# A change to a kernel

A Trainium2 kernel in Tile for eight cores. Each change is traced through the code before it is run; then its result is given, and at the end why.

## The inputs

From the reference program:

~~~python
D_MODEL = 1024
BATCH = 1
SEQ = 512
DEPTH = 2
N_A_LAYERS = DEPTH // 2
N_B_LAYERS = DEPTH - N_A_LAYERS
HEAD_DIM = 64
A_HEADS = D_MODEL // HEAD_DIM
A_WIDTH = A_HEADS * HEAD_DIM
B_WINDOWS = (128, 512, 2048)
B_DILATIONS = (1, 4, 16)
B_GROUPS = len(B_DILATIONS)
B_HEADS_PER_GROUP = D_MODEL // (2 * HEAD_DIM)
B_HEADS = B_GROUPS * B_HEADS_PER_GROUP
B_WIDTH = B_HEADS * HEAD_DIM
B_OUT_WIDTH = B_HEADS_PER_GROUP * HEAD_DIM
BLOCK = 128
NUM_BUCKETS = 32
MAX_DISTANCE = 2048
N_GROUPS = 4
EXPERTS_PER_GROUP = 4
N_EXPERTS = N_GROUPS * EXPERTS_PER_GROUP
TOP_K = 2
D_EXPERT = D_MODEL // 2
EPS = 1e-6
NEG = -1e30
SCALE = HEAD_DIM ** -0.5
kernel_name = "fox_dilated_yoco_hmoe"
_drawn_inputs = setup_float32
def setup_float32(seed: int = 0) -> dict:
    key = jax.random.key(0)
    ks = jax.random.split(key, 24)
    f32 = jnp.float32
    def nrm(k, shape, scale):
        return scale * jax.random.normal(k, shape, f32)
    def gain(k, shape):
        return 1.0 + 0.05 * jax.random.normal(k, shape, f32)
    res = (2 * DEPTH) ** -0.5
    return {
        "x": jax.random.normal(ks[0], (BATCH, SEQ, D_MODEL), f32),
        "a_norm": gain(ks[1], (N_A_LAYERS, D_MODEL)),
        "a_w_in": nrm(ks[2], (N_A_LAYERS, D_MODEL, 3 * A_WIDTH + A_HEADS), D_MODEL ** -0.5),
        "a_b_f": 2.0 + 0.5 * jax.random.normal(ks[3], (N_A_LAYERS, A_HEADS), f32),
        "a_q_gain": gain(ks[4], (N_A_LAYERS, HEAD_DIM)),
        "a_k_gain": gain(ks[5], (N_A_LAYERS, HEAD_DIM)),
        "a_w_out": nrm(ks[6], (N_A_LAYERS, A_WIDTH, D_MODEL), A_WIDTH ** -0.5 * res),
        "kv_norm": gain(ks[7], (D_MODEL,)),
        "kv_w": nrm(ks[8], (D_MODEL, 2 * B_WIDTH), D_MODEL ** -0.5),
        "kv_k_gain": gain(ks[9], (HEAD_DIM,)),
        "rel_bias": nrm(ks[10], (NUM_BUCKETS, B_HEADS), 0.5),
        "b_norm": gain(ks[11], (N_B_LAYERS, D_MODEL)),
        "b_w_q": nrm(ks[12], (N_B_LAYERS, D_MODEL, B_WIDTH), D_MODEL ** -0.5),
        "b_q_gain": gain(ks[13], (N_B_LAYERS, HEAD_DIM)),
        "b_w_out": nrm(ks[14], (N_B_LAYERS, B_OUT_WIDTH, D_MODEL), B_OUT_WIDTH ** -0.5 * res),
        "ffn_norm": gain(ks[15], (DEPTH, D_MODEL)),
        "moe_w_group": nrm(ks[16], (DEPTH, D_MODEL, N_GROUPS), D_MODEL ** -0.5),
        "moe_b_group": nrm(ks[17], (DEPTH, N_GROUPS), 0.01),
        "moe_w_expert": nrm(ks[18], (DEPTH, D_MODEL, N_EXPERTS), D_MODEL ** -0.5),
        "moe_b_expert": nrm(ks[19], (DEPTH, N_EXPERTS), 0.01),
        "moe_w_gate": nrm(ks[20], (DEPTH, N_EXPERTS, D_MODEL, D_EXPERT), D_MODEL ** -0.5),
        "moe_w_up": nrm(ks[21], (DEPTH, N_EXPERTS, D_MODEL, D_EXPERT), D_MODEL ** -0.5),
        "moe_w_down": nrm(ks[22], (DEPTH, N_EXPERTS, D_EXPERT, D_MODEL), D_EXPERT ** -0.5 * res),
    }
def setup_float32(seed=0):
    import zlib
    import numpy as np
    out = dict(_drawn_inputs(seed))
    spreads = {}
    factors = {'a_q_gain': 4.479,
     'a_k_gain': 3.84,
     'kv_norm': 6.537,
     'kv_k_gain': 8.0,
     'b_norm': 7.496,
     'b_q_gain': 8.0,
     'moe_b_group': 6.325,
     'moe_b_expert': 7.592}
    for name, (base, spread) in spreads.items():
        noise = np.random.default_rng([zlib.crc32(name.encode()), seed]).standard_normal(out[name].shape)
        drawn = base * np.exp(spread * noise) if base else spread * noise
        out[name] = __import__('jax').numpy.asarray(drawn.astype(out[name].dtype))
    for name, factor in factors.items():
        out[name] = (out[name] * factor).astype(out[name].dtype)
    return out
def setup_inputs():
    return {k: jnp.asarray(v).astype(jnp.bfloat16) for k, v in setup_float32(0).items()}
~~~

## The kernel

This version passes the check below. Parts that the changes do not touch are left out, as marked.

~~~python
import math
from contextlib import ExitStack
import numpy as np
import ml_dtypes
from concourse import mybir, bass
from concourse.kernels.custom_comms.mesh import tile_mesh_einops_device
F32 = mybir.dt.float32
F16 = mybir.dt.float16
BF = mybir.dt.bfloat16
ACT = mybir.ActivationFunctionType
OP = mybir.AluOpType
AX = mybir.AxisListType
G8 = [list(range(8))]
S = 512
D = 1024
EPS = 1e-6
NEG = -1e30
CAP = 96
BROW = {"0q": (0, 384, 0, False), "0k": (384, 384, 0, True), "1q": (768, 256, 1, False),
        "1k": (1024, 256, 1, True), "2q": (1280, 256, 2, False), "2k": (1536, 256, 2, True)}
BL = 1792
def input_shard_spec():
    e8 = (None, ("core_a", "core_b", "hbm"), None, None)
    return {"moe_w_gate": e8, "moe_w_up": e8, "moe_w_down": e8}
def _bucket(dist):
    d = np.maximum(dist, 16).astype(np.float32)
    large = 16 + (np.log(d / np.float32(16)) / np.float32(math.log(2048 / 16)) * np.float32(16)).astype(np.int32)
    large = np.minimum(large, 31)
    return np.where(dist < 16, dist, large)
def _consts():
# ... lines 31 to 39 left out
    cb = np.concatenate([blk, mask, mask.T, tri, ones], axis=1).astype(bf)
    iota = np.tile(r[None, :].astype(np.float32), (128, 1))
    oh = np.zeros((33, BL), np.float32)
    def rows(o, n, g, delta):
        step = (1, 4, 4)[g]
        ok = (delta >= 0) & ((delta <= 128) if g < 2 else (delta % 4 == 0))
        bk = np.where(ok, _bucket(np.maximum(delta, 0) * step), 32)
        oh[bk, o + np.arange(n)] = 1.0
    for name, (o, n, g, up) in BROW.items():
        m = np.arange(n)
        rows(o, n, g, m - 127 if up else n - 129 - m if g == 0 else 127 - m)
    qr = np.tile(np.array([-64.0, -1.0, 0.0])[:, None], (1, 2 * S)).astype(np.float16)
    return dict(idb=idn.astype(bf), idh=idn.astype(np.float16), cb=cb, iota=iota.astype(np.float16), oh=oh.astype(bf),
                cf=np.concatenate([tri_in, pair], axis=1), qr=qr)
def kernel(tc, ins, outs):
    nc = tc.nc
    pid = nc.partition_id()
    cd = {k: nc.inline_tensor(a, name="k_" + k) for k, a in _consts().items()}
    x_d = ins["x"][0]
    SYNC = mybir.DependencyInfo(mybir.DependencyClass.Sync, mybir.DependencyReason.DATA)
    def after(d, *ups):
        for u in ups:
            tc.add_manual_dep(d.ins, u.ins.name, SYNC, reason="pace")
        return d
    with ExitStack() as es:
        sb = es.enter_context(tc.sbuf_pool(name="sb", bufs=1))
        wk = es.enter_context(tc.sbuf_pool(name="wk", bufs=2))
        ps = es.enter_context(tc.psum_pool(name="ps", bufs=1))
        dr = es.enter_context(tc.tile_pool(name="dr", bufs=1, space=bass.MemoryType.DRAM))
        def mmt(shape, dt=F32, name="mm"):
            return ps.tile(shape, dt, tag="mm", bufs=5, name=name)
        def tpt(shape, dt, name="tp"):
            return ps.tile(shape, dt, tag="tp", bufs=2, name=name)
        def act_t(shape, dt=F32, name="ac"):
            return ps.tile(shape, dt, tag="ac", bufs=1, name=name)
        V, A, T, P_, SP = nc.vector, nc.scalar, nc.tensor, nc.gpsimd, nc.sync
        ET = mybir.EngineType
        inorder = {ET.PE, ET.Activation, ET.DVE}
        A.preload_act_table_set("natural_log_exp_and_others")
        xt = sb.tile([128, 4, D], BF, tag="p8", name="xt")
        for t in range(4):
            SP.dma_start(out=xt[:, t], in_=x_d[t * 128:(t + 1) * 128, :])
        anb = sb.tile([128, D], BF, name="anb")
        A.dma_start(out=anb[:], in_=ins["a_norm"][0].partition_broadcast(128))
        identt = sb.tile([128, 128], F16, name="identt")
        ident = identt[:]
        A.dma_start(out=identt[:], in_=cd["idh"][:, :])
        wa = sb.tile([128, 8, 386], BF, name="wa")
        win = ins["a_w_in"][0].rearrange("(k p) e -> p k e", p=128)
        SP.dma_start(out=wa[:, :, 384:386], in_=win[:, :, bass.ds(pid * 2 + 3072, 2)])
        for j in (2, 1, 0):
            SP.dma_start(out=wa[:, :, j * 128:(j + 1) * 128], in_=win[:, :, bass.ds(pid * 128 + j * 1024, 128)])
        idbt = sb.tile([128, 128], BF, name="idbt")
        identb = idbt[:]
        A.dma_start(out=idbt[:], in_=cd["idb"][:, :])
        nrm = sb.tile([20, 128], BF, name="nrm")
        cb = sb.tile([128, 640], BF, name="cb")
        cf = sb.tile([128, 256], F32, name="cf")
        def bcast(src, n, name):
            t = sb.tile([128, n], BF, name=name)
            P_.dma_start(out=t[:], in_=src.partition_broadcast(128))
            return t
        bfb = bcast(ins["a_b_f"][0, bass.ds(pid * 2, 2)], 2, "bfb")
        for i, src in enumerate((ins["a_q_gain"][0], ins["a_k_gain"][0], ins["b_q_gain"][0], ins["kv_k_gain"][:])):
            A.dma_start(out=nrm[16 + i:17 + i, :].rearrange("o (a d) -> o a d", a=2), in_=src.unsqueeze(0).unsqueeze(0).to_broadcast([1, 2, 64]))
        A.dma_start(out=nrm[0:8, :], in_=ins["kv_norm"][:].rearrange("(k p) -> k p", p=128))
        A.dma_start(out=nrm[8:16, :], in_=ins["b_norm"][0].rearrange("(k p) -> k p", p=128))
        A.dma_start(out=cb[:], in_=cd["cb"][:, :])
        A.dma_start(out=cf[:], in_=cd["cf"][:, :])
        blkb, maskb, maskT, trib, onesb = (cb[:, i * 128:(i + 1) * 128] for i in range(5))
        tri_f, pair = cf[:, 0:128], cf[:, 128:256]
        qa = sb.tile([67, 2, S], F16, name="qa")
        ka = sb.tile([67, 2, S], F16, name="ka")
        A.dma_start(out=qa[64:67].rearrange("p h s -> p (h s)"), in_=cd["qr"][:, :])
        iotat = sb.tile([128, 128], F16, name="iotat")
        iota = iotat[:]
        P_.dma_start(out=iotat[:], in_=cd["iota"][:, :])
        rel = sb.tile([33, 3], BF, name="rel")
        P_.memset(rel[32:33, :], NEG)
        P_.dma_start(out=rel[0:32, :].unsqueeze(2), in_=ins["rel_bias"].rearrange("b (g h) -> b g h", g=3)[:, :, bass.ds(pid, 1)])
        oh = sb.tile([33, BL], BF, tag="hB", name="oh")
        P_.dma_start(out=oh[:], in_=cd["oh"][:, :])
        xloc = sb.tile([128, 512], BF, name="xloc")
# ... lines 123 to 125 left out
        for l in range(2):
            t = sb.tile([128, 512], BF, name=f"fng{l}")
# ... lines 128 to 130 left out
            t = sb.tile([64, 20], BF, name=f"rb{l}")
# ... lines 132 to 134 left out
            t = sb.tile([128, 8, 20], BF, name=f"wr{l}")
            wr.append(t)
        def load_wr(l):
            SP.dma_start(out=wr[l][:, :, 0:4], in_=ins["moe_w_group"][l].rearrange("(k p) e -> p k e", p=128))
            SP.dma_start(out=wr[l][:, :, 4:20], in_=ins["moe_w_expert"][l].rearrange("(k p) e -> p k e", p=128))
        load_wr(0)
        wao = sb.tile([128, 8, D], BF, tag="r16", name="wao")
        SP.dma_start(out=wao[:], in_=ins["a_w_out"][0].rearrange("(k p) e -> p k e", p=128))
        W = {}
        def load_w(l, nm, e, *ups):
            src = ins["moe_w_" + nm]
            n = 4 if nm == "down" else 8
            t = sb.tile([128, n, D if nm == "down" else 512], BF, tag=f"w_{nm}{e}", name=f"w_{nm}{l}{e}")
            after(SP.dma_start(out=t[:], in_=src[l, e].rearrange("(k p) f -> p k f", p=128)), *ups)
            W[l, nm, e] = t
        load_w(0, "gate", 0)
        load_w(0, "up", 0)
        load_w(0, "gate", 1)
        load_w(0, "up", 1)
        epsb = sb.tile([128, 1], F32, name="epsb")
        P_.memset(epsb[:], EPS)
        ones64 = sb.tile([128, 64], F16, name="ones64")
        P_.memset(ones64[:], 1.0)
        onesf = sb.tile([128, 128], F32, name="onesf")
        P_.memset(onesf[:], 1.0)
        cumx = sb.tile([128, 4, 2, 3], F16, name="cumx")
        P_.memset(cumx[:], 1.0)
        nmx = sb.tile([128, 4, 2, 3], F16, name="nmx")
        P_.memset(nmx[:], -1.0)
        P_.memset(nmx[:, :, :, 0:1], -64.0)
        def lnexp_rsqrt(out, in_, scale, tmp):
            A.activation(tmp, in_, ACT.Ln, bias=epsb[0:in_.shape[0], :], scale=scale)
            A.activation(out, tmp, ACT.Exp, scale=-0.5)
        oT = sb.tile([128, 8, 64], F16, name="oT")
        ng = sb.tile([128, 20], F32, name="ng")
        xT = sb.tile([128, 8, S], F16, tag="x8", name="xT")
        ssx = sb.tile([128, 4], F32, name="ssx")
        rx = sb.tile([128, 4], F32, name="rx")
        v = sb.tile([128, 4, 128], F16, name="v")
        def norm_rows(pp, half, name):
            cs = slice(half * 256, half * 256 + 256)
            sq = wk.tile([128, 256], BF, tag="sq", name=name + "sq")
            A.activation(sq[:], pp[:, cs], ACT.Square)
            ssp = mmt([128, 256], F32, name + "ss")
            T.matmul(ssp[:], blkb, sq[:], start=True, stop=True)
            rk = wk.tile([128, 256], F32, tag="rk", name=name + "rk")
            lnexp_rsqrt(rk[:], ssp[:], 1.0 / 64, rk[:])
            return rk
        with tc.manual_schedule(engines=inorder):
            pv = mmt([128, 4, 128], F32, "pv")
            fp = act_t([128, 4, 2], F32, "fp")
            xns = []
            for t in range(4):
                junk = wk.tile([128, D], BF, tag="junk", bufs=1, name="junk")
                if t % 2:
                    V.scalar_tensor_tensor(junk[:], xt[:, t], 1.0, xt[:, t], OP.mult, OP.mult, accum_out=ssx[:, t:t + 1])
                else:
                    A.activation(junk[:], xt[:, t], ACT.Square, accum_out=ssx[:, t:t + 1])
                lnexp_rsqrt(rx[:, t:t + 1], ssx[:, t:t + 1], 1.0 / D, rx[:, t:t + 1])
                xn = wk.tile([128, D], F16, tag="xn16", name="xn16")
                V.scalar_tensor_tensor(xn[:], xt[:, t], rx[:, t:t + 1], anb[:], OP.mult, OP.mult)
                tp = tpt([128, 8, 128], F16, "xtp")
                for k in range(8):
                    T.transpose(tp[:, k], xn[:, k * 128:(k + 1) * 128], ident)
                A.copy(xT[:, :, t * 128:(t + 1) * 128], tp[:])
# ... lines 200 to 204 left out
            zf = sb.tile([128, 4, 2], F32, name="zf")
            V.tensor_tensor(zf[:], fp[:], bfb[:].unsqueeze(1).to_broadcast([128, 4, 2]), OP.add)
            zflat = zf[:].rearrange("p t h -> p (t h)")
            za = sb.tile([128, 8], F32, name="za")
            V.scalar_tensor_tensor(za[:], zflat, -1.0, zflat, OP.mult, OP.min)
            ze = sb.tile([128, 8], F32, name="ze")
            A.activation(ze[:], za[:], ACT.Exp)
            A.activation(ze[:], ze[:], ACT.Ln, bias=1.0)
            lf = sb.tile([128, 4, 2], F32, name="lf")
            V.scalar_tensor_tensor(lf[:].rearrange("p t h -> p (t h)"), zflat, 0.0, ze[:], OP.min, OP.subtract)
            A.copy(v[:], pv[:])
# ... lines 216 to 218 left out
            cp = act_t([128, 4, 2], F32, "cp")
# ... lines 220 to 224 left out
            rks = [norm_rows(pk, 0, "k0")]
            for k in range(8):
                T.matmul(pq[:], wa[:, k, 0:128], xT[:, k], start=(k == 0), stop=(k == 7))
                if k == 2:
                    rks.append(norm_rows(pk, 1, "k1"))
# ... lines 230 to 233 left out
            for half in range(2):
                cs = slice(half * 256, half * 256 + 256)
                for h in range(2):
                    hp = slice(h * 64, (h + 1) * 64)
                    V.tensor_tensor(ka[0:64, h, cs], pk[hp, cs], rks[half][hp, :], OP.mult)
            A.copy(ka[64:67], kc[:])
            ng_ps = act_t([128, 20], BF, "ng_ps")
            T.transpose(ng_ps[:], nrm[:], identb[0:20, 0:20])
            V.tensor_copy(ng[:], ng_ps[:])
            gq = sb.tile([128, 2], F32, name="gq")
            V.scalar_tensor_tensor(gq[:, 0:1], ng[:, 16:17], 0.125, ng[:, 17:18], OP.mult, OP.mult)
            V.scalar_tensor_tensor(gq[:, 1:2], ng[:, 18:19], 0.125, ng[:, 19:20], OP.mult, OP.mult)
            rqs = [norm_rows(pq, half, f"q{half}") for half in range(2)]
            for half in range(2):
                cs = slice(half * 256, half * 256 + 256)
                for h in range(2):
                    hp = slice(h * 64, (h + 1) * 64)
                    V.scalar_tensor_tensor(qa[0:64, h, cs], pq[hp, cs], gq[hp, 0:1], rqs[half][hp, :], OP.mult, OP.mult)
            pTs = {}
            def s_max(t):
                N = (t + 1) * 128
                ts = slice(t * 128, N)
                for h in range(2):
                    sc = mmt([128, N], F32, "sc")
                    T.matmul(sc[:], qa[0:66, h, ts], ka[0:66, h, 0:N], start=True, stop=False)
                    T.matmul(sc[:, ts], ident, maskb, start=False, stop=True)
                    V.tensor_reduce(nmx[:, t, h, 2:3], sc[:], AX.X, OP.max, negate=True)
            def s_row(t):
                nt = tpt([3, 2, 128], F16, "nt")
                for h in range(2):
                    T.transpose(nt[:, h], nmx[:, t, h], ident)
                V.tensor_copy(qa[64:67, :, t * 128:(t + 1) * 128], nt[:])
            def s_exp(t):
                ts = slice(t * 128, (t + 1) * 128)
                for h in range(2):
                    st = mmt([128, t + 1, 128], F32, "st")
                    for b in range(t + 1):
                        T.matmul(st[:, b], ka[:, h, b * 128:(b + 1) * 128], qa[:, h, ts], start=True, stop=(b < t))
                    T.matmul(st[:, t], ident, maskT, start=False, stop=True)
                    pT = wk.tile([128, 4, 128], F16, tag=f"pT{h}", name="pT")
                    A.activation(pT[:, 0:t + 1], st[:], ACT.Exp)
                    pTs[t, h] = pT
            def s_pv(t):
                po = mmt([128, 2, 128], F32, "po")
                for o in range(2):
                    for b in range(t + 1):
                        for h in range(2):
                            hp = slice(h * 64, (h + 1) * 64)
                            T.matmul(po[hp, o], ones64[:] if o else v[:, b, hp], pTs[t, h][:, b], start=(b == 0), stop=(b == t))
                rd = wk.tile([128, 128], F32, name="rd")
                V.reciprocal(rd[:], po[:, 1])
                V.tensor_tensor(oT[:, 2 * t:2 * t + 2, :].rearrange("p a b -> p (a b)"), po[:, 0], rd[:], OP.mult)
            s_max(0)
            s_max(1)
            s_row(0)
            s_exp(0)
            s_max(2)
            s_row(1)
            s_exp(1)
            s_pv(0)
            s_max(3)
            s_row(2)
            s_exp(2)
            s_pv(1)
            s_row(3)
            s_exp(3)
            s_pv(2)
            s_pv(3)
        def gather(out, in_, pat, **kw):
            tile_mesh_einops_device(tc, out, in_, repeat=pat, replica_groups=G8, **kw)
        def a2a(out, in_, pat, **kw):
            tile_mesh_einops_device(tc, out, in_, rearrange=pat, replica_groups=G8, **kw)
        oR = sb.tile([128, 8, 64], F16, name="oR")
        a2a(oR[:], oT[:], "R p S f -> S p R f")
        brow = sb.tile([128, BL], BF, tag="hA", name="brow")
        bias = {}
        def build_bias():
            relb = sb.tile([33, 3, 128], BF, name="relb")
            V.tensor_copy(relb[:], rel[:].unsqueeze(2).to_broadcast([33, 3, 128]))
            for g, (o, n) in enumerate(((0, 768), (768, 512), (1280, 512))):
                for i, c0 in enumerate(range(o, o + n, n // 2)):
                    pp = mmt([128, n // 2], F32, "bb")
                    T.matmul(pp[:], relb[:, g], oh[:, c0:c0 + n // 2], start=True, stop=True)
                    (V.tensor_copy if i else A.copy)(brow[:, c0:c0 + n // 2], pp[:])
            bscr = dr.tile([128, BL], BF, name="bscr")
            SP.dma_start(out=bscr[:], in_=brow[:])
            bs = bscr[:]
            for nm, (o, n, g, up) in BROW.items():
                t = sb.tile([128, n - 128], BF, name="bias" + nm)
                SP.dma_start(out=t[:], in_=bass.AP(bs.tensor, bs.offset + o + 127, [[BL - 1, 128], [1, n - 128]]))
                bias[nm] = t
        def out_proj(lhs, w, n, res, h):
            pp = mmt([128, 512], F32, "opj")
            first = None
            for r in range(8):
                for hf in range(2):
                    i = T.matmul(pp[hf * 64:(hf + 1) * 64, :], lhs[:, r], w[:, r, hf * 512:(hf + 1) * 512], start=(r == 0), stop=(r == 7))
                    first = first or i
            V.tensor_tensor(h[:], res[:], pp[:], OP.add)
            return first
        def rstd_of(h):
            ss = wk.tile([128, 1], F32, name="ss")
            junk = wk.tile([128, D], BF, tag="junk", bufs=1, name="junk2")
            A.activation(junk[:, 0:512], h[:], ACT.Square, accum_out=ss[:])
            sp = act_t([128, 1], F32, "ssp")
            T.matmul(sp[:], pair, ss[:], start=True, stop=True)
            rs = wk.tile([128, 1], F32, name="rs")
            lnexp_rsqrt(rs[:], sp[:], 1.0 / D, rs[:])
            return rs
        h1 = sb.tile([128, 512], F32, name="h1")
        first_op = out_proj(oR, wao, 8, xloc, h1)
        def moe(l, h, hout):
            marks = {}
            u = sb.tile([128, 512], F16, tag="t_u", name=f"u{l}")
# ... lines 348 to 352 left out
            uT = sb.tile([128, 4, 128], F16, tag="t_uT", name=f"uT{l}")
# ... lines 354 to 357 left out
            xn = sb.tile([128, 512], F16, tag="t_xn", name=f"xn{l}")
            V.scalar_tensor_tensor(xn[:], h[:], rs[:], fng[l][:], OP.mult, OP.mult)
            xg = sb.tile([128, 8, 512], F16, tag="x8", name=f"xg{l}")
            gather(xg[:], xn[:], "R (q p) c -> S (R p) q c", sizes={"q": 8})
            L = wk.tile([64, 20], F32, name="L")
            V.scalar_tensor_tensor(L[:], lp[:], rs[0:64, :], rbias[l][:], OP.mult, OP.add)
            ngm = wk.tile([64, 1], F32, name="ngm")
            V.tensor_reduce(ngm[:], L[:, 0:4], AX.X, OP.max, negate=True)
            eg = wk.tile([64, 4], F32, name="eg")
            gs = wk.tile([64, 1], F32, name="gs")
            A.activation(eg[:], L[:, 0:4], ACT.Exp, bias=ngm[:], accum_out=gs[:])
            gm = wk.tile([64, 4], F32, name="gm")
            V.tensor_scalar(gm[:], L[:, 0:4], ngm[:], 0.0, OP.add, OP.is_lt)
            el = wk.tile([64, 4, 4], F32, name="el")
            V.scalar_tensor_tensor(el[:], gm[:].unsqueeze(2).to_broadcast([64, 4, 4]), NEG, L[:, 4:20].rearrange("p (g e) -> p g e", g=4), OP.mult, OP.add)
            m8 = wk.tile([64, 8], F32, name="m8")
            elf = el[:].rearrange("p g e -> p (g e)")
            V.max(m8[:], elf)
            nm1 = wk.tile([64, 1], F32, name="nm1")
            V.tensor_scalar(nm1[:], m8[:, 0:1], -1.0, None, OP.mult)
            ee = wk.tile([64, 16], F32, name="ee")
            A.activation(ee[:], elf, ACT.Exp, bias=nm1[:])
            gu = wk.tile([64, 16], F32, name="gu")
            dn = wk.tile([64, 1], F32, name="dn")
# ... lines 382 to 384 left out
            Gt = sb.tile([64, 16], F32, tag="t_Gt", name=f"Gt{l}")
            V.tensor_scalar(Gt[:], gu[:], dn[:], None, OP.mult)
            Ga = sb.tile([128, 4, 16], F32, tag="t_Ga", name=f"Ga{l}")
            gather(Ga[:], Gt[:], "R (t p) c -> S (R p) t c", sizes={"t": 4})
            m = sb.tile([128, 4, 2], BF, tag="t_m", name=f"m{l}")
            marks["g"] = V.tensor_scalar(m[:], Ga[:, :, bass.ds(pid * 2, 2)], 0.0, None, OP.is_gt)
            g16 = sb.tile([128, 4, 2], F16, tag="t_g16", name=f"g16{l}")
# ... lines 392 to 396 left out
            pm = sb.tile([128, 4, 2], F32, tag="t_pm", name=f"pm{l}")
            V.tensor_scalar(pm[:], m[:], -1000.0, 1000.0, OP.mult, OP.add)
            V.tensor_tensor(pm[:], pm[:], pos[:], OP.add)
            P = sb.tile([128, 4, 2, CAP], F16, tag="t_P", name=f"P{l}")
# ... lines 401 to 403 left out
            xs = sb.tile([128, 8, 2 * CAP], F16, tag="t_xs", name=f"xs{l}")
# ... lines 405 to 412 left out
            PT = sb.tile([CAP, 2, S], F16, tag="t_PT", name=f"PT{l}")
            gsl = sb.tile([CAP, 2], F32, tag="t_gsl", name=f"gsl{l}")
            for e in range(2):
# ... lines 416 to 421 left out
                sg = wk.tile([128, 4, CAP], F32, name="sg")
                A.activation(sg[:], pg[:], ACT.Silu)
                hid = wk.tile([128, 4, CAP], BF, name="hid")
# ... lines 425 to 434 left out
            y = sb.tile([CAP, 2, D], BF, tag="t_y", name=f"y{l}")
            A.preload_act_table_set("natural_log_exp_and_others")
# ... lines 437 to 445 left out
            part = sb.tile([128, 8, 512], BF, tag="p8", name=f"part{l}")
            rc = sb.tile([128, 8, 512], BF, tag="r8", name=f"rc{l}")
# ... lines 448 to 465 left out
        h2 = sb.tile([128, 512], F32, name="h2")
        wkv = sb.tile([128, 8, 576], BF, name="wkv")
        wbo = sb.tile([64, 8, D], BF, tag="r16", name="wbo")
        load_w(0, "down", 0, first_op)
# ... lines 470 to 477 left out
        wkf = wkv[:].bitcast(F16)
        for k in range(8):
            for o, n in ((0, 3), (64, 3), (384, 3)):
                c = 8 + k if o == 0 else k
# ... lines 482 to 486 left out
        after(SP.dma_start(out=wbo[:], in_=ins["b_w_out"][0].rearrange("(k p) e -> p k e", p=64)), mk["g"])
        load_wr(1)
        qc = sb.tile([65, 3, S], F16, name="qc")
        kc2 = sb.tile([65, 3, S], F16, name="kc2")
        P_.memset(kc2[64:65], 1.0)
        v0 = sb.tile([128, 4, 128], F16, name="v0")
        v12 = sb.tile([128, 4, 2, 128], F16, name="v12")
        P_.memset(v0[:], 1.0)
        P_.memset(v12[:], 1.0)
        mT = sb.tile([64, 8, 64], F16, name="mT")
        nm0 = sb.tile([128, 4], F16, name="nm0")
        nm12 = sb.tile([128, 2, 4], F16, name="nm12")
        rs = rstd_of(h2)
        hs16 = sb.tile([128, 512], F16, name="hs16")
        V.tensor_scalar(hs16[:], h2[:], rs[:], None, OP.mult)
        tp = tpt([128, 4, 128], F16, "hstp")
        for k in range(4):
            T.transpose(tp[:, k], hs16[:, k * 128:(k + 1) * 128], ident)
        hsT = sb.tile([128, 2, 4, 64], F16, name="hsT")
        V.tensor_copy(hsT[:], tp[:].rearrange("p k (h f) -> p h k f", h=2))
        xall = sb.tile([128, 8, 512], F16, tag="x8", name="xall")
        gather(xall[:], hsT[:].rearrange("p h k f -> p (h k) f"), "R p k f -> S p k (R f)")
        cmark = {}
        def perm(ap):
            return ap.rearrange("p (j r) -> p r j", r=4)
        with tc.manual_schedule(engines=inorder):
            pqks = {}
            def projC(g):
                pp = mmt([128, S], F32, "pqk")
                for k in range(8):
                    rhs = xall[:, k] if g == 0 else perm(xall[:, k])
                    cmark[g] = T.matmul(pp[:], wkf[:, k, g * 128:(g + 1) * 128], rhs, start=(k == 0), stop=(k == 7))
                pqks[g] = pp
            def normC(g):
                pp = pqks[g]
                for half in range(2):
                    cs = slice(half * 256, half * 256 + 256)
                    rk = norm_rows(pp, half, f"c{half}")
                    V.scalar_tensor_tensor(qc[0:64, g, cs], pp[0:64, cs], gq[0:64, 1:2], rk[0:64, :], OP.mult, OP.mult)
                    V.tensor_tensor(kc2[0:64, g, cs], pp[64:128, cs], rk[64:128, :], OP.mult)
            def s12(g):
                sc = mmt([128, 4, 128], F32, "sc12")
                for r in range(4):
                    rs_ = slice(r * 128, (r + 1) * 128)
                    T.matmul(sc[:, r], qc[0:64, g, rs_], kc2[0:64, g, rs_], start=(r == 0), stop=False)
                T.matmul(sc[:], ident, bias[f"{g}q"][:].unsqueeze(1).to_broadcast([128, 4, 128]), start=False, stop=True)
                V.tensor_reduce(nm12[:, g - 1, :], sc[:], AX.X, OP.max, negate=True)
            def s0():
                for ts in ((0, 1), (2, 3)):
                    sc = mmt([128, 2, 256], F32, "sc0")
                    for t in ts:
                        o = 0 if t else 128
                        T.matmul(sc[:, t % 2, o:256], qc[0:64, 0, t * 128:(t + 1) * 128], kc2[0:64, 0, max(t - 1, 0) * 128:(t + 1) * 128], start=(t % 2 == 0), stop=False)
                        T.matmul(sc[:, t % 2, o:256], ident, bias["0q"][:, o:256], start=False, stop=(t % 2 == 1))
                    if ts[0] == 0:
                        V.tensor_reduce(nm0[:, 0:1], sc[:, 0, 128:256], AX.X, OP.max, negate=True)
                        V.tensor_reduce(nm0[:, 1:2], sc[:, 1], AX.X, OP.max, negate=True)
                    else:
                        V.tensor_reduce(nm0[:, 2:4], sc[:], AX.X, OP.max, negate=True)
            projC(1)
            projC(2)
            normC(1)
            projC(0)
            normC(2)
            s12(1)
            pv0 = act_t([128, 4, 64], F32, "pv0")
            for t in range(4):
                for k in range(8):
                    T.matmul(pv0[:, t], xall[:, k, t * 128:(t + 1) * 128], wkf[:, k, 384:448], start=(k == 0), stop=(k == 7))
            normC(0)
            s12(2)
            A.copy(v0[:, :, 0:64], pv0[:])
            pv12 = act_t([128, 4, 128], F32, "pv12")
            for r in range(2):
                for k in range(8):
                    T.matmul(pv12[:, r], perm(xall[:, k])[:, r], wkf[:, k, 448:576], start=(k == 0), stop=(k == 7))
            s0()
            V.tensor_tensor(nm12[:, 0], nm12[:, 0], nm12[:, 1], OP.min)
            for r in range(2, 4):
                for k in range(8):
                    T.matmul(pv12[:, r], perm(xall[:, k])[:, r], wkf[:, k, 448:576], start=(k == 0), stop=(k == 7))
# ... lines 568 to 573 left out
            r12 = sb.tile([1, S], F16, name="r12")
# ... lines 575 to 580 left out
            for g in (1, 2):
# ... lines 582 to 586 left out
                ex[g] = wk.tile([128, 4, 128], F16, tag="ex12", name="ex12")
                A.activation(ex[g][:], st[:], ACT.Exp)
            for b0 in (0, 2):
# ... lines 590 to 594 left out
                e = wk.tile([128, 512], F16, tag="ex0", name="ex0")
# ... lines 596 to 604 left out
            rd = sb.tile([64, S], F32, name="rdc")
            V.reciprocal(rd[:], po[64:128, :])
# ... lines 607 to 610 left out
        mR = sb.tile([64, 8, 64], F16, name="mR")
        a2a(mR[:], mT[:], "R p S f -> S p R f")
        h3 = sb.tile([128, 512], F32, name="h3")
        out_proj(mR, wbo, 8, h2, h3)
        h4 = sb.tile([128, 512], BF, name="h4")
        moe(1, h3, h4)
        fin = sb.tile([128, 8, 512], BF, name="fin")
# ... lines 618 to 623 left out
~~~

## The check

Each version is built for the chip and then run in the instruction-level simulator with its race detector on. The run must end, and the outputs must be finite and agree with the reference within bounds. A version can fail by a data race, a semaphore race, a deadlock, NaN or inf, wrong values, a read of memory that it has not written, or a refusal by the build. The simulator fills memory that was never written with NaN and refuses most reads of bytes that still belong to an earlier tile. Tile gives a tile its slot at its first write; tiles of one tag take their slots in the order in which the code first writes them, while other ready work may be reordered; a deadlock over slots is found when the kernel is built.

## Change 1, to the kernel above

~~~diff
--- before.py
+++ after.py
@@ -77,40 +77,52 @@
         inorder = {ET.PE, ET.Activation, ET.DVE}
         A.preload_act_table_set("natural_log_exp_and_others")
         xt = sb.tile([128, 4, D], BF, tag="p8", name="xt")
+        nrm = sb.tile([28, 128], BF, name="nrm")
+        idbt = sb.tile([128, 128], BF, name="idbt")
+        identb = idbt[:]
+        SP.dma_start(out=idbt[:], in_=cd["idb"][:, :])
+        SP.dma_start(out=nrm[0:8, :], in_=ins["a_norm"][0].rearrange("(k p) -> k p", p=128))
         for t in range(4):
             SP.dma_start(out=xt[:, t], in_=x_d[t * 128:(t + 1) * 128, :])
-        anb = sb.tile([128, D], BF, name="anb")
-        A.dma_start(out=anb[:], in_=ins["a_norm"][0].partition_broadcast(128))
-        identt = sb.tile([128, 128], F16, name="identt")
-        ident = identt[:]
-        A.dma_start(out=identt[:], in_=cd["idh"][:, :])
         wa = sb.tile([128, 8, 386], BF, name="wa")
         win = ins["a_w_in"][0].rearrange("(k p) e -> p k e", p=128)
+        cb = sb.tile([128, 640], BF, name="cb")
+        cf = sb.tile([128, 256], F32, name="cf")
         SP.dma_start(out=wa[:, :, 384:386], in_=win[:, :, bass.ds(pid * 2 + 3072, 2)])
         for j in (2, 1, 0):
             SP.dma_start(out=wa[:, :, j * 128:(j + 1) * 128], in_=win[:, :, bass.ds(pid * 128 + j * 1024, 128)])
-        idbt = sb.tile([128, 128], BF, name="idbt")
-        identb = idbt[:]
-        A.dma_start(out=idbt[:], in_=cd["idb"][:, :])
-        nrm = sb.tile([20, 128], BF, name="nrm")
-        cb = sb.tile([128, 640], BF, name="cb")
-        cf = sb.tile([128, 256], F32, name="cf")
+            if j == 2:
+                SP.dma_start(out=cf[:], in_=cd["cf"][:, :])
+            if j == 1:
+                SP.dma_start(out=cb[:], in_=cd["cb"][:, :])
+        identt = sb.tile([128, 128], F16, name="identt")
+        ident = identt[:]
+        SP.dma_start(out=identt[:], in_=cd["idh"][:, :])
         def bcast(src, n, name):
             t = sb.tile([128, n], BF, name=name)
             P_.dma_start(out=t[:], in_=src.partition_broadcast(128))
             return t
+        epsb = sb.tile([128, 1], F32, name="epsb")
+        P_.memset(epsb[:], EPS)
+        onesf = sb.tile([128, 128], F32, name="onesf")
+        P_.memset(onesf[:], 1.0)
         bfb = bcast(ins["a_b_f"][0, bass.ds(pid * 2, 2)], 2, "bfb")
+        ones64 = sb.tile([128, 64], F16, name="ones64")
+        P_.memset(ones64[:], 1.0)
+        cumx = sb.tile([128, 4, 2, 3], F16, name="cumx")
+        P_.memset(cumx[:], 1.0)
+        nmx = sb.tile([128, 4, 2, 3], F16, name="nmx")
+        P_.memset(nmx[:], -1.0)
+        P_.memset(nmx[:, :, :, 0:1], -64.0)
         for i, src in enumerate((ins["a_q_gain"][0], ins["a_k_gain"][0], ins["b_q_gain"][0], ins["kv_k_gain"][:])):
-            A.dma_start(out=nrm[16 + i:17 + i, :].rearrange("o (a d) -> o a d", a=2), in_=src.unsqueeze(0).unsqueeze(0).to_broadcast([1, 2, 64]))
-        A.dma_start(out=nrm[0:8, :], in_=ins["kv_norm"][:].rearrange("(k p) -> k p", p=128))
-        A.dma_start(out=nrm[8:16, :], in_=ins["b_norm"][0].rearrange("(k p) -> k p", p=128))
-        A.dma_start(out=cb[:], in_=cd["cb"][:, :])
-        A.dma_start(out=cf[:], in_=cd["cf"][:, :])
+            P_.dma_start(out=nrm[24 + i:25 + i, :].rearrange("o (a d) -> o a d", a=2), in_=src.unsqueeze(0).unsqueeze(0).to_broadcast([1, 2, 64]))
+        P_.dma_start(out=nrm[8:16, :], in_=ins["kv_norm"][:].rearrange("(k p) -> k p", p=128))
+        P_.dma_start(out=nrm[16:24, :], in_=ins["b_norm"][0].rearrange("(k p) -> k p", p=128))
         blkb, maskb, maskT, trib, onesb = (cb[:, i * 128:(i + 1) * 128] for i in range(5))
         tri_f, pair = cf[:, 0:128], cf[:, 128:256]
         qa = sb.tile([67, 2, S], F16, name="qa")
         ka = sb.tile([67, 2, S], F16, name="ka")
-        A.dma_start(out=qa[64:67].rearrange("p h s -> p (h s)"), in_=cd["qr"][:, :])
+        P_.dma_start(out=qa[64:67].rearrange("p h s -> p (h s)"), in_=cd["qr"][:, :])
         iotat = sb.tile([128, 128], F16, name="iotat")
         iota = iotat[:]
         P_.dma_start(out=iotat[:], in_=cd["iota"][:, :])
@@ -147,63 +159,70 @@
             t = sb.tile([128, n, D if nm == "down" else 512], BF, tag=f"w_{nm}{e}", name=f"w_{nm}{l}{e}")
             after(SP.dma_start(out=t[:], in_=src[l, e].rearrange("(k p) f -> p k f", p=128)), *ups)
             W[l, nm, e] = t
-        load_w(0, "gate", 0)
-        load_w(0, "up", 0)
-        load_w(0, "gate", 1)
-        load_w(0, "up", 1)
-        epsb = sb.tile([128, 1], F32, name="epsb")
-        P_.memset(epsb[:], EPS)
-        ones64 = sb.tile([128, 64], F16, name="ones64")
-        P_.memset(ones64[:], 1.0)
-        onesf = sb.tile([128, 128], F32, name="onesf")
-        P_.memset(onesf[:], 1.0)
-        cumx = sb.tile([128, 4, 2, 3], F16, name="cumx")
-        P_.memset(cumx[:], 1.0)
-        nmx = sb.tile([128, 4, 2, 3], F16, name="nmx")
-        P_.memset(nmx[:], -1.0)
-        P_.memset(nmx[:, :, :, 0:1], -64.0)
+        for e in range(2):
+            for nm in ("gate", "up"):
+                load_w(0, nm, e)
+        load_w(0, "down", 0)
         def lnexp_rsqrt(out, in_, scale, tmp):
             A.activation(tmp, in_, ACT.Ln, bias=epsb[0:in_.shape[0], :], scale=scale)
             A.activation(out, tmp, ACT.Exp, scale=-0.5)
         oT = sb.tile([128, 8, 64], F16, name="oT")
-        ng = sb.tile([128, 20], F32, name="ng")
+        ng = sb.tile([128, 28], F32, name="ng")
         xT = sb.tile([128, 8, S], F16, tag="x8", name="xT")
         ssx = sb.tile([128, 4], F32, name="ssx")
         rx = sb.tile([128, 4], F32, name="rx")
+        ec = sb.tile([128, 4], F32, name="ec")
+        dg = sb.tile([128, 4, 128], BF, name="dg")
         v = sb.tile([128, 4, 128], F16, name="v")
-        def norm_rows(pp, half, name):
+        gq = sb.tile([128, 2], F32, name="gq")
+        def row_sq(pp, name):
+            sq = wk.tile([128, S], BF, tag="sq", name=name + "sq")
+            A.activation(sq[:], pp[:], ACT.Square)
+            return sq
+        def row_sum(sq, extra, name):
+            ssp = tpt([128, S], F32, name + "ss")
+            if extra is not None:
+                T.matmul(ssp[:], onesb, extra, start=True, stop=False)
+            T.matmul(ssp[:], blkb, sq[:], start=extra is None, stop=True)
+            return ssp
+        def row_rs(ssp, half, eps, name):
             cs = slice(half * 256, half * 256 + 256)
-            sq = wk.tile([128, 256], BF, tag="sq", name=name + "sq")
-            A.activation(sq[:], pp[:, cs], ACT.Square)
-            ssp = mmt([128, 256], F32, name + "ss")
-            T.matmul(ssp[:], blkb, sq[:], start=True, stop=True)
-            rk = wk.tile([128, 256], F32, tag="rk", name=name + "rk")
-            lnexp_rsqrt(rk[:], ssp[:], 1.0 / 64, rk[:])
+            rk = wk.tile([128, 256], F32, tag="rk", bufs=4, name=name + "rk")
+            A.activation(rk[:], ssp[:, cs], ACT.Ln, bias=epsb[:] if eps else 0.0, scale=1.0 / 64)
+            A.activation(rk[:], rk[:], ACT.Exp, scale=-0.5)
             return rk
+        def halves():
+            for half in range(2):
+                yield half, slice(half * 256, half * 256 + 256)
+        def dummy(n, rhs):
+            if n:
+                pp = tpt([128, S], F32, "warm")
+                for i in range(n):
+                    T.matmul(pp[:], ident, rhs, start=True, stop=True)
         with tc.manual_schedule(engines=inorder):
+            ng_ps = act_t([128, 28], BF, "ng_ps")
+            T.transpose(ng_ps[:, 0:8], nrm[0:8, :], identb[0:8, 0:8])
+            V.tensor_copy(ng[:, 0:8], ng_ps[:, 0:8])
+            for t in range(4):
+                tp = tpt([128, 8, 128], BF, "xtp")
+                for k in range(8):
+                    T.transpose(tp[:, k], xt[:, t, k * 128:(k + 1) * 128], identb)
+                V.tensor_tensor(xT[:, :, t * 128:(t + 1) * 128], tp[:], ng[:, 0:8].unsqueeze(2).to_broadcast([128, 8, 128]), OP.mult)
+                junk = wk.tile([128, D], BF, tag="junk", bufs=1, name="junk")
+                A.activation(junk[:], xt[:, t], ACT.Square, accum_out=ssx[:, t:t + 1])
+            lnexp_rsqrt(rx[:], ssx[:], 1.0 / D, rx[:])
+            V.tensor_scalar(ec[:], ssx[:], 64 * EPS / D, 64 * EPS * EPS, OP.mult, OP.add)
+            V.tensor_tensor(dg[:], identb.unsqueeze(1).to_broadcast([128, 4, 128]), ec[:].unsqueeze(2).to_broadcast([128, 4, 128]), OP.mult)
             pv = mmt([128, 4, 128], F32, "pv")
             fp = act_t([128, 4, 2], F32, "fp")
-            xns = []
-            for t in range(4):
-                junk = wk.tile([128, D], BF, tag="junk", bufs=1, name="junk")
-                if t % 2:
-                    V.scalar_tensor_tensor(junk[:], xt[:, t], 1.0, xt[:, t], OP.mult, OP.mult, accum_out=ssx[:, t:t + 1])
-                else:
-                    A.activation(junk[:], xt[:, t], ACT.Square, accum_out=ssx[:, t:t + 1])
-                lnexp_rsqrt(rx[:, t:t + 1], ssx[:, t:t + 1], 1.0 / D, rx[:, t:t + 1])
-                xn = wk.tile([128, D], F16, tag="xn16", name="xn16")
-                V.scalar_tensor_tensor(xn[:], xt[:, t], rx[:, t:t + 1], anb[:], OP.mult, OP.mult)
-                tp = tpt([128, 8, 128], F16, "xtp")
-                for k in range(8):
-                    T.transpose(tp[:, k], xn[:, k * 128:(k + 1) * 128], ident)
-                A.copy(xT[:, :, t * 128:(t + 1) * 128], tp[:])
             for t in range(4):
                 for k in range(8):
                     T.matmul(fp[:, t], xT[:, k, t * 128:(t + 1) * 128], wa[:, k, 384:386], start=(k == 0), stop=(k == 7))
                 for k in range(8):
                     T.matmul(pv[:, t], xT[:, k, t * 128:(t + 1) * 128], wa[:, k, 256:384], start=(k == 0), stop=(k == 7))
             zf = sb.tile([128, 4, 2], F32, name="zf")
-            V.tensor_tensor(zf[:], fp[:], bfb[:].unsqueeze(1).to_broadcast([128, 4, 2]), OP.add)
+            V.tensor_tensor(zf[:], fp[:], rx[:].unsqueeze(2).to_broadcast([128, 4, 2]), OP.mult)
+            V.tensor_tensor(zf[:], zf[:], bfb[:].unsqueeze(1).to_broadcast([128, 4, 2]), OP.add)
             zflat = zf[:].rearrange("p t h -> p (t h)")
             za = sb.tile([128, 8], F32, name="za")
             V.scalar_tensor_tensor(za[:], zflat, -1.0, zflat, OP.mult, OP.min)
@@ -212,43 +231,47 @@
             A.activation(ze[:], ze[:], ACT.Ln, bias=1.0)
             lf = sb.tile([128, 4, 2], F32, name="lf")
             V.scalar_tensor_tensor(lf[:].rearrange("p t h -> p (t h)"), zflat, 0.0, ze[:], OP.min, OP.subtract)
-            A.copy(v[:], pv[:])
+            for t in range(4):
+                V.tensor_scalar(v[:, t], pv[:, t], rx[:, t:t + 1], None, OP.mult)
             pk, pq = mmt([128, S], F32, "pk"), mmt([128, S], F32, "pq")
             for k in range(8):
                 T.matmul(pk[:], wa[:, k, 128:256], xT[:, k], start=(k == 0), stop=(k == 7))
+            sqk = row_sq(pk, "k")
+            for k in range(3):
+                T.matmul(pq[:], wa[:, k, 0:128], xT[:, k], start=(k == 0), stop=False)
+            ssk = row_sum(sqk, dg[:].rearrange("p t c -> p (t c)"), "k")
+            rk = {}
+            for half, cs in halves():
+                rk[half] = row_rs(ssk, half, False, "k")
             cp = act_t([128, 4, 2], F32, "cp")
             for t in range(4):
                 for w in range(t + 1):
                     T.matmul(cp[:, t], tri_f if w == t else onesf[:], lf[:, w], start=(w == 0), stop=(w == t))
             V.tensor_scalar(cumx[:, :, :, 0], cp[:], 1.0 / 64, None, OP.mult)
             V.scalar_tensor_tensor(cumx[:, :, :, 1], cumx[:, :, :, 0], -64.0, cp[:], OP.mult, OP.add)
-            rks = [norm_rows(pk, 0, "k0")]
-            for k in range(8):
-                T.matmul(pq[:], wa[:, k, 0:128], xT[:, k], start=(k == 0), stop=(k == 7))
-                if k == 2:
-                    rks.append(norm_rows(pk, 1, "k1"))
+            for k in range(3, 8):
+                T.matmul(pq[:], wa[:, k, 0:128], xT[:, k], start=False, stop=(k == 7))
+            sqq = row_sq(pq, "q")
             kc = tpt([3, 2, S], F16, "kc")
             for h in range(2):
                 for t in range(4):
                     T.transpose(kc[:, h, t * 128:(t + 1) * 128], cumx[:, t, h], ident)
-            for half in range(2):
-                cs = slice(half * 256, half * 256 + 256)
+            T.transpose(ng_ps[:], nrm[:], identb[0:28, 0:28])
+            V.tensor_copy(ng[:, 8:28], ng_ps[:, 8:28])
+            V.scalar_tensor_tensor(gq[:, 0:1], ng[:, 24:25], 0.125, ng[:, 25:26], OP.mult, OP.mult)
+            V.scalar_tensor_tensor(gq[:, 1:2], ng[:, 26:27], 0.125, ng[:, 27:28], OP.mult, OP.mult)
+            ssq = row_sum(sqq, dg[:].rearrange("p t c -> p (t c)"), "q")
+            rq = {}
+            for half, cs in halves():
                 for h in range(2):
                     hp = slice(h * 64, (h + 1) * 64)
-                    V.tensor_tensor(ka[0:64, h, cs], pk[hp, cs], rks[half][hp, :], OP.mult)
-            A.copy(ka[64:67], kc[:])
-            ng_ps = act_t([128, 20], BF, "ng_ps")
-            T.transpose(ng_ps[:], nrm[:], identb[0:20, 0:20])
-            V.tensor_copy(ng[:], ng_ps[:])
-            gq = sb.tile([128, 2], F32, name="gq")
-            V.scalar_tensor_tensor(gq[:, 0:1], ng[:, 16:17], 0.125, ng[:, 17:18], OP.mult, OP.mult)
-            V.scalar_tensor_tensor(gq[:, 1:2], ng[:, 18:19], 0.125, ng[:, 19:20], OP.mult, OP.mult)
-            rqs = [norm_rows(pq, half, f"q{half}") for half in range(2)]
-            for half in range(2):
-                cs = slice(half * 256, half * 256 + 256)
+                    V.tensor_tensor(ka[0:64, h, cs], pk[hp, cs], rk[half][hp, :], OP.mult)
+                rq[half] = row_rs(ssq, half, False, "q")
+                A.copy(ka[64:67, half], kc[:, half])
+            for half, cs in halves():
                 for h in range(2):
                     hp = slice(h * 64, (h + 1) * 64)
-                    V.scalar_tensor_tensor(qa[0:64, h, cs], pq[hp, cs], gq[hp, 0:1], rqs[half][hp, :], OP.mult, OP.mult)
+                    V.scalar_tensor_tensor(qa[0:64, h, cs], pq[hp, cs], gq[hp, 0:1], rq[half][hp, :], OP.mult, OP.mult)
             pTs = {}
             def s_max(t):
                 N = (t + 1) * 128
@@ -274,28 +297,29 @@
                     A.activation(pT[:, 0:t + 1], st[:], ACT.Exp)
                     pTs[t, h] = pT
             def s_pv(t):
-                po = mmt([128, 2, 128], F32, "po")
-                for o in range(2):
+                po = act_t([128, 2, 128], F32, "po")
+                for o in (1, 0):
                     for b in range(t + 1):
                         for h in range(2):
                             hp = slice(h * 64, (h + 1) * 64)
                             T.matmul(po[hp, o], ones64[:] if o else v[:, b, hp], pTs[t, h][:, b], start=(b == 0), stop=(b == t))
                 rd = wk.tile([128, 128], F32, name="rd")
-                V.reciprocal(rd[:], po[:, 1])
+                A.activation(rd[:], po[:, 1], ACT.Ln)
+                A.activation(rd[:], rd[:], ACT.Exp, scale=-1.0)
                 V.tensor_tensor(oT[:, 2 * t:2 * t + 2, :].rearrange("p a b -> p (a b)"), po[:, 0], rd[:], OP.mult)
             s_max(0)
             s_max(1)
+            s_max(2)
             s_row(0)
+            s_max(3)
+            s_row(1)
             s_exp(0)
-            s_max(2)
-            s_row(1)
+            s_row(2)
             s_exp(1)
             s_pv(0)
-            s_max(3)
-            s_row(2)
+            s_row(3)
             s_exp(2)
             s_pv(1)
-            s_row(3)
             s_exp(3)
             s_pv(2)
             s_pv(3)
@@ -309,7 +333,7 @@
         bias = {}
         def build_bias():
             relb = sb.tile([33, 3, 128], BF, name="relb")
-            V.tensor_copy(relb[:], rel[:].unsqueeze(2).to_broadcast([33, 3, 128]))
+            tc.keep_in_program_order(V.tensor_copy(relb[:], rel[:].unsqueeze(2).to_broadcast([33, 3, 128])))
             for g, (o, n) in enumerate(((0, 768), (768, 512), (1280, 512))):
                 for i, c0 in enumerate(range(o, o + n, n // 2)):
                     pp = mmt([128, n // 2], F32, "bb")
@@ -433,7 +457,7 @@
                     T.matmul(gp[:], P[:, t, e], g16[:, t, e:e + 1], start=(t == 0), stop=(t == 3))
                 V.tensor_copy(gsl[:, e:e + 1], gp[:])
             y = sb.tile([CAP, 2, D], BF, tag="t_y", name=f"y{l}")
-            A.preload_act_table_set("natural_log_exp_and_others")
+            tc.keep_in_program_order(A.preload_act_table_set("natural_log_exp_and_others"))
             for e in range(2):
                 for half in range(2):
                     pp = mmt([CAP, 512], F32, "yp")
@@ -466,7 +490,6 @@
         h2 = sb.tile([128, 512], F32, name="h2")
         wkv = sb.tile([128, 8, 576], BF, name="wkv")
         wbo = sb.tile([64, 8, D], BF, tag="r16", name="wbo")
-        load_w(0, "down", 0, first_op)
         load_w(0, "down", 1, first_op)
         mk = moe(0, h1, h2)
         build_bias()
@@ -478,7 +501,7 @@
         wkf = wkv[:].bitcast(F16)
         for k in range(8):
             for o, n in ((0, 3), (64, 3), (384, 3)):
-                c = 8 + k if o == 0 else k
+                c = 16 + k if o == 0 else 8 + k
                 if o < 384:
                     vi, vo = (w[:, k, 0:384].rearrange("p (g c) -> p g c", g=3)[:, :, o:o + 64] for w in (wkv, wkf))
                 else:
@@ -511,19 +534,18 @@
             return ap.rearrange("p (j r) -> p r j", r=4)
         with tc.manual_schedule(engines=inorder):
             pqks = {}
-            def projC(g):
-                pp = mmt([128, S], F32, "pqk")
-                for k in range(8):
+            def projC(g, ks):
+                if 0 in ks:
+                    pqks[g] = mmt([128, S], F32, "pqk")
+                for k in ks:
                     rhs = xall[:, k] if g == 0 else perm(xall[:, k])
-                    cmark[g] = T.matmul(pp[:], wkf[:, k, g * 128:(g + 1) * 128], rhs, start=(k == 0), stop=(k == 7))
-                pqks[g] = pp
-            def normC(g):
+                    cmark[g] = T.matmul(pqks[g][:], wkf[:, k, g * 128:(g + 1) * 128], rhs, start=(k == 0), stop=(k == 7))
+            def normC(g, ssp):
                 pp = pqks[g]
-                for half in range(2):
-                    cs = slice(half * 256, half * 256 + 256)
-                    rk = norm_rows(pp, half, f"c{half}")
-                    V.scalar_tensor_tensor(qc[0:64, g, cs], pp[0:64, cs], gq[0:64, 1:2], rk[0:64, :], OP.mult, OP.mult)
-                    V.tensor_tensor(kc2[0:64, g, cs], pp[64:128, cs], rk[64:128, :], OP.mult)
+                rk = {half: row_rs(ssp, half, True, "c") for half in range(2)}
+                for half, cs in halves():
+                    V.scalar_tensor_tensor(qc[0:64, g, cs], pp[0:64, cs], gq[0:64, 1:2], rk[half][0:64, :], OP.mult, OP.mult)
+                    V.tensor_tensor(kc2[0:64, g, cs], pp[64:128, cs], rk[half][64:128, :], OP.mult)
             def s12(g):
                 sc = mmt([128, 4, 128], F32, "sc12")
                 for r in range(4):
@@ -543,28 +565,36 @@
                         V.tensor_reduce(nm0[:, 1:2], sc[:, 1], AX.X, OP.max, negate=True)
                     else:
                         V.tensor_reduce(nm0[:, 2:4], sc[:], AX.X, OP.max, negate=True)
-            projC(1)
-            projC(2)
-            normC(1)
-            projC(0)
-            normC(2)
+            def proj_v0(ts):
+                for t in ts:
+                    for k in range(8):
+                        T.matmul(pv0[:, t], xall[:, k, t * 128:(t + 1) * 128], wkf[:, k, 384:448], start=(k == 0), stop=(k == 7))
+            def proj_v12(rs_):
+                for r in rs_:
+                    for k in range(8):
+                        T.matmul(pv12[:, r], perm(xall[:, k])[:, r], wkf[:, k, 448:576], start=(k == 0), stop=(k == 7))
+            dummy(8, hsT[:].rearrange("p h k f -> p (h k f)"))
+            projC(1, range(8))
+            sq = row_sq(pqks[1], "c1")
+            projC(2, range(4))
+            normC(1, row_sum(sq, None, "c1"))
+            projC(2, range(4, 8))
+            sq = row_sq(pqks[2], "c2")
+            projC(0, range(4))
+            normC(2, row_sum(sq, None, "c2"))
+            projC(0, range(4, 8))
+            sq = row_sq(pqks[0], "c0")
+            pv0 = act_t([128, 4, 64], F32, "pv0")
+            pv12 = mmt([128, 4, 128], F32, "pv12")
+            proj_v0(range(4))
+            normC(0, row_sum(sq, None, "c0"))
             s12(1)
-            pv0 = act_t([128, 4, 64], F32, "pv0")
-            for t in range(4):
-                for k in range(8):
-                    T.matmul(pv0[:, t], xall[:, k, t * 128:(t + 1) * 128], wkf[:, k, 384:448], start=(k == 0), stop=(k == 7))
-            normC(0)
+            proj_v12(range(2))
             s12(2)
             A.copy(v0[:, :, 0:64], pv0[:])
-            pv12 = act_t([128, 4, 128], F32, "pv12")
-            for r in range(2):
-                for k in range(8):
-                    T.matmul(pv12[:, r], perm(xall[:, k])[:, r], wkf[:, k, 448:576], start=(k == 0), stop=(k == 7))
             s0()
             V.tensor_tensor(nm12[:, 0], nm12[:, 0], nm12[:, 1], OP.min)
-            for r in range(2, 4):
-                for k in range(8):
-                    T.matmul(pv12[:, r], perm(xall[:, k])[:, r], wkf[:, k, 448:576], start=(k == 0), stop=(k == 7))
+            proj_v12(range(2, 4))
             nr = tpt([1, 2, S], F16, "nr")
             for t in range(4):
                 T.transpose(nr[:, 0, t * 128:(t + 1) * 128], nm0[:, t:t + 1], ident)
@@ -603,7 +633,8 @@
                 n = 256 if b < 3 else 128
                 T.matmul(po[:, b * 128:b * 128 + n], v0[:, b], ex[0, b // 2 * 2][:, (b % 2) * 256:(b % 2) * 256 + n], start=False, stop=(b == 3))
             rd = sb.tile([64, S], F32, name="rdc")
-            V.reciprocal(rd[:], po[64:128, :])
+            A.activation(rd[:], po[64:128, :], ACT.Ln)
+            A.activation(rd[:], rd[:], ACT.Exp, scale=-1.0)
             V.tensor_tensor(mT[:].rearrange("p a b -> p (a b)"), po[0:64, :], rd[:], OP.mult)
         for e in range(2):
             for nm in ("gate", "up", "down"):
~~~

### Trace

1. Hunks in order.
- Loads: `nrm` grows to 28 rows (a_norm 0:8, kv_norm 8:16, b_norm 16:24, gains 24:28). `anb` goes. Several DMAs move to SP or Pool, and memsets move up.
- `load_w(0, "down", 0)` moves up and loses its `first_op` dependency.
- `ng` becomes [128, 28]; `ec`, `dg` and an early `gq` are new. `norm_rows` is split into `row_sq`, `row_sum` (tag "tp") and `row_rs` (`rk`, bufs=4). `dummy` is new.
- Manual block: `ng_ps` (tag "ac") is written first. Raw `xt` is transposed, and `rx` is applied after the projections. A second transpose into `ng_ps` follows `cp`.
- Attention A: the s_max order changes, `po` moves to "ac", and the reciprocal becomes Ln and Exp.
- `keep_in_program_order` is added twice.
- wkf scaling: `c` becomes 16+k or 8+k.
- Phase C: split projections, `pv12` moves to "mm", Ln/Exp for `rdc`.

2. Are the rows of `nrm` and the columns of `ng` consistent? For o == 0 (q), `c = 16 + k` takes b_norm for k = 0, 3 and 7: columns 16, 19, 23, matching rows 16:24. For k and v, `8 + k` takes kv_norm columns 8, 11, 15. `gq` uses 24:25 with 25:26 (a_q, a_k), and 26:27 with 27:28 (b_q, kv_k), in the order of the enumerate. All 28 rows are written by the DMAs into 0:8, 8:16, 16:24 and `24 + i`. The layout closes.

3. Is the deferred normalisation right? With y the raw projection and rx = (ss/D + EPS)^-0.5, the head norm of y·rx equals y / sqrt(mean(y²) + EPS·(ss/D + EPS)). The added term, times 64, is `64 * EPS / D` times ss plus `64 * EPS * EPS`, which is `ec`. `dg` holds ec on the diagonals. The matmul of `onesb` with it gives ec[c, t] in every row, and `scale=1.0 / 64` divides it back. `zf` and `v` take `rx` per token. The values close.

4. Are the new operands legal? `xtp` is [128, 8, 128] BF, 2048 bytes, one bank; V reads it with one SBUF operand. `kc` is [3, 2, 512] F16, 2048 bytes. `row_sum` is 512 F32, 2048 bytes. `dg` has two SBUF inputs, both starting at partition 0. `ec` reads `ssx`, written by four ACTIVATEs. The PSUM page of the Trainium skill allows VectorE one PSUM tensor input and any dtype for reads, which these respect. No refusal here.

5. Tag "ac" has `bufs=1`. Its users inside the first manual block, by first write:
- `ng_ps`, at `T.transpose(ng_ps[:, 0:8], nrm[0:8, :], identb[0:8, 0:8])`;
- `fp`, at `T.matmul(fp[:, t], xT[:, k, ...], wa[:, k, 384:386], ...)`, first with t=0, k=0;
- `cp`, at `T.matmul(cp[:, t], ...)`, first with t=0, w=0;
- then `po` of s_pv(0).

Question: is `ng_ps` finished before `fp` takes the one slot? Its first reader is `V.tensor_copy(ng[:, 0:8], ng_ps[:, 0:8])`, early. After `cp`, however, come `T.transpose(ng_ps[:], nrm[:], identb[0:28, 0:28])` and `V.tensor_copy(ng[:, 8:28], ng_ps[:, 8:28])`. Both name the same tile object. Between the first transpose and these lines no `ng_ps = act_t(...)` appears; the old one, which stood just before the transpose, is deleted in this hunk.

6. What does that do to the slot? A tile's release depends on all its accessors, so `ng_ps` holds the "ac" slot until the second transpose and the second copy are done. Following PE's order:
- `ng_ps` columns 0:8: takes the slot;
- 32 `xtp` transposes for t = 0..3: tag "tp", independent of "ac";
- the `fp` matmul t=0, k=0: needs the "ac" slot, so waits for the release of `ng_ps`;
- pv, pk, part of pq, ssk, the `cp` matmuls, the rest of pq, the `kc` transposes;
- the second `ng_ps` transpose: an accessor that the release waits for.

The block is `tc.manual_schedule(engines=inorder)`, and `inorder` contains `ET.PE`. PE therefore cannot issue the second transpose ahead of the `fp` matmul. `fp` waits for the release, the release waits for the second transpose, and that transpose stands behind `fp` in PE's queue order.

7. Could anything break the cycle? A second "ac" slot would, but `act_t` fixes `bufs=1`. Even with the order of the queue ignored, the second transpose lies behind `fp` through data:
- the `kc` transposes ahead of it read `cumx`, which comes from `cp`;
- `cp` reads `lf`, which comes from `zf`, which reads `fp`.

The second transpose itself reads only `nrm` and `identb`, so only PE's forced order holds it; that order is enough. `cp`, next on the same slot, is stuck the same way. The tile being small does not help, since slots are one bank each. The wait is therefore unsatisfiable on every schedule with PE in order.

8. Remaining "tp" places. `ssk`, `kc` and `ssq` share two slots. `ssq` takes the slot of `ssk`, whose readers, both `row_rs` calls, precede it. `kc` is read by `A.copy(ka[64:67, half], kc[:, half])` later, and the first `nt` can follow that. The copies run with half as head index 0 and 1, covering `ka`'s dimension of 2. These close.

9. Attention A. The order is s_exp(0), s_exp(1), s_pv(0), s_exp(2), s_pv(1), s_exp(3): each `pT{h}` tag has two slots, and s_exp(2) follows the PV of t=0. `po` in "ac" is reused only after its read into `oT`. The Ln of `po[:, 1]` sees a positive sum of exponentials. No fault.

10. Phase C. "mm" holds pqk1, pqk2, pqk0, sc12(1) and `pv12`: five, by first write. sc12(2) takes pqk1's slot after normC(1). `pv0` alone sits on "ac" there. `rk` with bufs=4 covers two per call. Since `anb` and both `xn16` slots go, 6144 bytes against about 4 KiB of growth in `dg`, `sq` and `rk`, SBUF shrinks slightly.

11. The moved load. `load_w(0, "down", 0)` is the first writer of its tag, so it needs no release. How `keep_in_program_order` behaves is the builder's affair; the Trainium skill does not say. Left-out lines in `_consts` and `moe` do not bear on step 6.

12. Weighing: the only fault found is the long life of `ng_ps` across `fp` and `cp` on a one-slot tag, with PE in program order. It is certain on any schedule and precedes any execution, because a deadlock over slots is found when the kernel is built. The remaining doubt is whether the builder would treat the re-used tile differently, for example as a use after release. The forecast is a slot deadlock at build.

Verdict before the run: it deadlocks (chance of passing: 4 in 100).

### Result

The version deadlocked.

~~~text
concourse.bass_interp.DeadlockException: Deadlock detected!
Tile fp_260 (needed by I-261, InstMatmult from kernel.py::220) is waiting for a slot of tag 'ac' of pool 'ps' (bufs=1); all of that tag's slots are held by ng_ps_204.
If the tiles on a line above must be live at the same time, raise bufs= for their tag or give some of them another tag.
Core 0, ins I-262, InstMatmult from kernel.py::220 deadlocked waiting for instruction I-261, InstMatmult from kernel.py::220 to start in instruction I-262
Core 0, ins I-263, InstMatmult from kernel.py::220 deadlocked waiting for instruction I-262, InstMatmult from kernel.py::220 to start in instruction I-263
Core 0, ins I-269, InstMatmult from kernel.py::222 deadlocked waiting for instruction I-268, InstMatmult from kernel.py::220 to start in instruction I-269
Core 0, ins I-270, InstMatmult from kernel.py::222 deadlocked waiting for instruction I-269, InstMatmult from kernel.py::222 to start in instruction I-270
Core 0, ins I-271, InstMatmult from kernel.py::222 deadlocked waiting for instruction I-270, InstMatmult from kernels/tile_own_6
~~~

## Trying a fix

Steps 5 and 6 found it: `fp_260`, needed by I-261 at line 220, waits for the one `ac` slot, which `ng_ps_204` holds for its second transpose behind `fp` in PE order. A repair gives that transpose a fresh tile, restoring the deleted `act_t` call after `cp`.

~~~diff
--- before.py
+++ after.py
@@ -257,4 +257,5 @@
                 for t in range(4):
                     T.transpose(kc[:, h, t * 128:(t + 1) * 128], cumx[:, t, h], ident)
+            ng_ps = act_t([128, 28], BF, "ng_ps")
             T.transpose(ng_ps[:], nrm[:], identb[0:28, 0:28])
             V.tensor_copy(ng[:, 8:28], ng_ps[:, 8:28])
~~~

The first `ng_ps` now ends with the copy of columns 0:8, so `fp` can start. `cp` follows the read into `zf`, the fresh tile follows the two `cumx` writes, and `po` follows the copy of columns 8:28. No slot or byte is added. The remaining risk is a second fault that the deadlock hid, in the moved loads, the deferred normalisation or phase C, whose left-out lines cannot be checked; the printed slot orders there close. Chance of passing: 85 in 100.

The patched version passed the check.

The run confirms that a fresh `ng_ps` before the second transpose cures the fault for the check; the patched version was not run on a chip. The order it adds, behind the readers of `cp`, is what the one slot needs, and no part of the change is given up. Giving the early `ng_ps` tag `tp` instead is another option by the printed slot orders, but it was not run; a second `ac` slot could not be added, as 5, 2 and 1 buffers fill the eight banks.

## Why change 1 failed

One slot serves one tile until its last accessor. That is the Tile rule that a tile's release depends on all its accessors. Before the change, `ng_ps` was created just before its only transpose, after the matmuls of `cp`, so no other tile of tag `ac` was first written between its first write and its last read.

On a chip. The build stops while the instructions are being ordered, so no program exists and nothing reaches a chip.

The trace in hindsight. Steps 5 and 6 decided it.

Step 7 is false in "the second transpose lies behind `fp` through data": it reads only `nrm` and `identb`, as the step itself says further down. So step 12's "certain on any schedule" is too wide: a forced order is needed, PE's or DVE's, since in DVE's the copy of columns 8:28 stands behind the read of `fp` into `zf`.

Step 3 leans on the left-out contents of `onesb` and `blkb`. The result settles step 12's doubt: the builder does not treat the reused tile differently. The patched version, which keeps all else, settles step 11's doubt about `keep_in_program_order` only as far as that check goes.

To carry over. When a change adds an earlier use of a pool tile but keeps the old late use on the same object, list the other tiles of its tag first written in between. With one slot, any such tile closes a cycle if its first write and the late use are on one in-order engine, or if the late use depends on that tile through data.
